# A change to a kernel

A Trainium2 kernel in raw Bass. Each change is traced through the code before it is run; then its result is given, and at the end why.

## The inputs

From the reference program:

~~~python
D_MODEL = 1024
BATCH = 1
SEQ = 256
DEPTH = 1
MEM_LEN = 256
RMS_EPS = 1e-6
SB_HEADS = 16
SB_HEAD_DIM = 64
SB_WIDTH = SB_HEADS * SB_HEAD_DIM
SB_BLOCK = 128
SSM_EXPAND = 2
SSM_INNER = SSM_EXPAND * D_MODEL
SSM_HEAD_DIM = 64
SSM_HEADS = SSM_INNER // SSM_HEAD_DIM
SSM_GROUPS = 4
SSM_STATE = 128
SSM_CONV = 4
SSM_CHUNK = 128
SSM_CONV_DIM = SSM_INNER + 2 * SSM_GROUPS * SSM_STATE
XA_HEADS = 4
XA_HEAD_DIM = D_MODEL // XA_HEADS
FFN_HIDDEN = ((8 * D_MODEL + 767) // 768) * 256
IN_SIZES = (SB_WIDTH, SB_WIDTH, SB_WIDTH, SSM_INNER, SSM_CONV_DIM, SSM_HEADS, D_MODEL, D_MODEL)
IN_WIDTH = 3 * SB_WIDTH + SSM_INNER + SSM_CONV_DIM + SSM_HEADS + 2 * D_MODEL
DEPTH_2 = 2
N_MIXERS = 3
HEAD_DIM = 64
N_MIX_HEADS = 12
MIX_WIDTH = N_MIX_HEADS * HEAD_DIM
N_MEM_HEADS = 4
MEM_WIDTH = N_MEM_HEADS * HEAD_DIM
OUT_WIDTH = MIX_WIDTH + MEM_WIDTH
Q_BLOCK = 128
MLA_Q_RANK = 256
MLA_KV_RANK = 128
MLA_NOPE_DIM = 64
MLA_ROPE_DIM = 32
MLA_V_DIM = 64
ROPE_THETA = 10000.0
def setup_inputs(seed=0):
    out = dict(first_inputs(seed))
    for name, value in second_inputs(seed + 1).items():
        if name != "x":
            out[name + "_2"] = value
    return out
def setup_inputs(seed=0):
    import zlib
    import numpy as np
    out = dict(_drawn_inputs(seed))
    spreads = {}
    factors = {'conv_b': 5.692,
     'g_ssm_norm': 3.977,
     'g_post_mix': 3.158,
     'g_pre_xa': 4.147,
     'g_mem': 2.731,
     'g_post_xa': 3.94,
     'g_pre_ffn': 3.745,
     'g_post_ffn': 5.345,
     'norm_mix_2': 3.481,
     'mem_norm_2': 8.0,
     'mem_q_gain_2': 8.0,
     'mem_k_gain_2': 8.0,
     'fox_q_gain_2': 8.0,
     'fox_k_gain_2': 8.0,
     'mla_qa_norm_2': 8.0,
     'mla_kva_norm_2': 5.242,
     'mla_q_gain_2': 8.0,
     'mla_k_gain_2': 8.0,
     'ffn_conv_b_2': 8.0}
    for name, (base, spread) in spreads.items():
        noise = np.random.default_rng([zlib.crc32(name.encode()), seed]).standard_normal(out[name].shape)
        drawn = base * np.exp(spread * noise) if base else spread * noise
        out[name] = jnp.asarray(drawn.astype(out[name].dtype))
    for name, factor in factors.items():
        out[name] = (out[name] * factor).astype(out[name].dtype)
    return out
~~~

## The kernel

This version passes the check below. Parts that the changes do not touch are left out, as marked.

~~~python
from contextlib import ExitStack
import math
import concourse.bass as bass
from concourse import mybir
F32 = mybir.dt.float32
F32R = mybir.dt.float32r
I32 = mybir.dt.int32
ALU = mybir.AluOpType
ACT = mybir.ActivationFunctionType
AX = mybir.AxisListType.X
P = 128
SEQ = 256
MT = SEQ // P
D = 1024
KD = D // P
# ... lines 16 to 26 left out
FFN = 2816
FT = FFN // P
# ... lines 29 to 65 left out
class Signal:
# ... lines 67 to 70 left out
    def at(self, *key):
        assert key not in self.counts, (self.name, key)
        self.n += 1
        self.counts[key] = self.n * self.unit
        return self.sem, self.unit
    def by(self, *key):
        return self.sem, self.unit if self.known is None else self.known[key]
class Kernel:
# ... lines 79 to 84 left out
    def memory(self):
        nc = self.nc
        self.top = -(-nc.sbuf_base // 64) * 64
        self.raw = self.sb("raw", [P, SLOTS, PIECE])
        self.w_hi = self.sb("w_hi", [P, SLOTS, PIECE], F32R)
# ... lines 90 to 95 stand in the diff
        self.res = self.sb("res", [P, MT, D])
        self.ident, self.ones, self.upto, self.beyond, self.neg_from, self.neg_ones, self.strict, self.causal = (
            self.sb(name, [P, P]) for name in ("ident", "ones", "upto", "beyond", "neg_from", "neg_ones", "strict", "causal"))
        self.half_neg = self.sb("half_neg", [P, 64])
        self.cols = self.sb("cols", [P, 5 * P])
        self.small = self.sb("small", [P, 16])
        self.diag_at = self.top
        self.diag = self.sb("diag", [P, 2, MT, P])
        self.squares = self.sb("squares", [P, 16])
        self.parts = self.sb("norm_parts", [P, 20])
        self.head_cols = self.sb("head_cols", [P, 16])
        self.bcast = self.sb("bcast", [P, 4, 32])
        self.inv_freq = self.sb("inv_freq", [P, 16])
        self.pos_i = self.sb("pos_i", [P, MT], I32)
        self.rotary = self.sb("rotary", [P, 2, MT, 16])
# ... lines 111 to 113 left out
        self.psum_a, self.psum_b, self.psum_c = (
            self.ctx.enter_context(nc.psum_tensor(n, [P, w], F32)) for n, w in (("psum_a", 1024), ("psum_b", 1024), ("psum_c", 2048)))
# ... lines 116 to 126 left out
        at = self.top
# ... lines 128 to 150 left out
        self.hid = [self.put(n, [P, 2, SEQ], o, F32R) for n, o in (("ffn_hidden_hi", at), ("ffn_hidden_lo", at + 2048))]
        self.pre = self.put("ffn_pre", [P, 2, 2, SEQ], at + 4096)
        self.h32 = self.put("ffn_h32", [P, 2, SEQ], at + 8192)
# ... lines 154 to 159 stand in the diff
        self.fm = self.put("fox_memory_q", [P, MT, MEM_W], at + 18528)
        self.qk_t = self.put("fox_qk_t", [P, 2, 2, SEQ], at + 20576)
        self.fprob = self.put("fox_prob", [P, 2, 2, 512], at + 24672)
# ... lines 163 to 168 left out
        self.k_mem_t = self.put("memory_k_t", [P, 2, SEQ], at + 38496)
# ... lines 170 to 173 left out
        self.k_mem_rows = self.put("memory_k_rows", [P, MT, MEM_W], y_lo_at + half)
# ... lines 175 to 193 left out
        self.top = at + 42240
    def sb(self, name, shape, dt=F32):
        tensor = self.nc.alloc_sbuf_tensor_at(name, shape, dt, offset=self.top)
        self.top += -(-4 * math.prod(shape[1:]) // 32) * 32
        return tensor
    def put(self, name, shape, offset, dt=F32):
        return self.nc.alloc_sbuf_tensor_at(name, shape, dt, offset=offset)
    def weights(self):
# ... lines 202 to 210 left out
        def halves(unit, mat, col, n=512, k0=0, first=0):
# ... lines 212 to 216 left out
        def ffn(tag, gu, dn):
# ... lines 218 to 265 left out
        for layer in range(2):
# ... lines 267 to 282 left out
        self.before = {name: UNITS[j - 2] for j, (name, _) in enumerate(UNITS) if j >= 2}
        self.col_of, at = {}, 0
# ... lines 285 to 289 left out
    def semaphores(self, known):
        def new(name, unit=1):
            s = Signal(self.nc, self.ctx, name, known, unit)
            self.signals.append(s)
            return s
# ... lines 295 to 311 left out
        self.dt_act, self.dt_dve, self.conv_act, self.conv_dve, self.conv_silu, self.xs_turned, self.xs_act, self.xs_dve = (
            new(n) for n in ("dt_act", "dt_dve", "conv_act", "conv_dve", "conv_silu", "xs_turned", "xs_act", "xs_dve"))
        self.cum_made, self.cum_exp = new("cum_made"), new("cum_exp")
        (self.ssd_rows, self.ssd_cb, self.ssd_bt, self.ssd_bn, self.ssd_xc, self.ssd_xd, self.ssd_cbm, self.ssd_state, self.ssd_state_in,
         self.ssd_off, self.ssd_skip, self.ssd_late, self.ssd_kept, self.ssd_seg, self.ssd_exp, self.ssd_decay, self.ssd_own,
         self.ssd_y) = (new("ssd_" + n) for n in (
             "rows", "cb", "bt", "bn", "xc", "xd", "cbm", "state", "state_in", "off", "skip", "late", "kept", "seg", "exp", "decay",
             "own", "y"))
        self.z_tanh, self.z_read, self.z_gated, self.z_sq, self.z_mean, self.z_root, self.z_norm, self.z_turned, self.z_hi, self.z_lo = (
            new("z_" + n) for n in ("tanh", "read", "gated", "sq", "mean", "root", "norm", "turned", "hi", "lo"))
        self.gate_made = new("gate_made")
        self.merge_made, self.merge_hi, self.merge_lo = (new("merge_" + n) for n in ("made", "hi", "lo"))
        self.rot_step, self.rot_made = new("rot_step"), new("rot_made")
        self.qk_in_v, self.rope_step_pool = new("sm_qk_in_v"), new("hd_rope_pool")
        (self.qk_turned, self.qk_in, self.scored, self.masked, self.peaked, self.peak_in, self.exped, self.inverse, self.normed,
# ... lines 327 to 334 stand in the diff
             "copy_act", "copy_dve", "sq", "sum", "mean", "root", "gate", "gate_act", "cum", "cum_hi", "cum_lo", "rope", "scaled", "p_in_v",
             "k_mem_turned", "k_mem_in", "fox_consts"))
        self.lat_sq, self.lat_mean, self.lat_root, self.k_r_in, self.q_rope_in, self.k_rope_in, self.up_made, self.up_act, self.up_dve, self.extra_in = (
            new(n) for n in ("lat_sq", "lat_mean", "lat_root", "k_r_in", "q_rope_in", "k_rope_in", "up_made", "up_act", "up_dve", "extra_in"))
# ... lines 339 to 352 left out
def tiles_of(x, c):
    return x.rearrange("p (c t) -> p c t", c=c)
def sync_program(k):
    sp = k.nc.sync
    for m, c in PARTS:
        sp.dma_start(k.res[:, m, part(c)], k.ins["x"][0, m * P:(m + 1) * P, part(c)]).then_inc(*k.x_in[m, c].at("x"))
    for p, (key, parts) in enumerate(k.pieces):
# ... lines 360 to 365 left out
def act_split(k, n=2):
    act = k.nc.scalar
    for p in range(k.act_split_at, min(k.act_split_at + n, len(k.pieces))):
        (key, parts), s = k.pieces[p], p % SLOTS
        size = parts[0][1] * parts[0][2]
        act.wait_ge(*k.arrived[s].by(*key, parts[-1][0]))
        if p >= SLOTS:
            act.wait_ge(*k.used.by(*k.pieces[p - SLOTS][0]))
        act.activation(k.w_hi[:, s, 0:size], k.raw[:, s, 0:size], ACT.Copy).then_inc(*k.rounded.at(*key))
    k.act_split_at += n
def dve_split(k, n=2):
    dve = k.nc.vector
    for p in range(k.dve_split_at, min(k.dve_split_at + n, len(k.pieces))):
        (key, parts), s = k.pieces[p], p % SLOTS
        size = parts[0][1] * parts[0][2]
        dve.wait_ge(*k.rounded.by(*key))
# ... lines 382 to 396 stand in the diff
    key, parts = k.pieces[p]
    n = parts[0][1] * parts[0][2] // 2
    return key, parts[-1][0], p % SLOTS, slice(n * h, n * h + n)
def act_split_half(k, h):
    act = k.nc.scalar
    key, last, s, at = half_of(k, k.act_split_at, h)
# ... lines 403 to 408 left out
    key, _, s, at = half_of(k, k.dve_split_at, h)
# ... lines 410 to 413 left out
def three(k, out_ap, l, r, start, stop):
    pe = k.nc.tensor
    pe.matmul(out_ap, l[0], r[0], start=start, stop=False, skip_group_check=True)
    pe.matmul(out_ap, l[0], r[1], start=False, stop=False, skip_group_check=True)
    return pe.matmul(out_ap, l[1], r[0], start=False, stop=stop, skip_group_check=True)
# ... lines 419 to 423 left out
    before, engines = k.before.get(unit, ("", ""))
# ... lines 425 to 429 left out
    pe, ps = k.nc.tensor, k.bank[unit]
# ... lines 431 to 433 left out
        for kt in range(4):
# ... lines 435 to 445 left out
def pe_natural_half(k, ps, key, act_in, n, half, after=None):
# ... lines 447 to 449 left out
    for kt in range(4):
# ... lines 451 to 460 left out
def act_copy_out(k, unit, dst, scale=1.0):
    act, ps = k.nc.scalar, k.bank[unit]
    act.wait_ge(*k.used.by(unit, 1))
    act.activation(dst, tiles_of(ps[:, 0:512], dst.shape[1]), ACT.Copy, scale=scale).then_inc(*k.out_act.at(unit))
def dve_copy_out(k, unit, dst, scale=1.0):
    dve, ps = k.nc.vector, k.bank[unit]
    dve.wait_ge(*k.used.by(unit, 1))
    dve.tensor_scalar(dst, tiles_of(ps[:, 512:1024], dst.shape[1]), scale, None, ALU.mult).then_inc(*k.out_dve.at(unit))
def act_norm(k, tag, src, which=0):
    at = 8 + 4 * which
    k.nc.scalar.activation(k.junk_rows[:, 0, :], src[:, 0, :], ACT.Square, accum_out=k.squares[:, at:at + 1]).then_inc(*k.norm_sq_act.at(tag))
def dve_norm_sums(k, tag, src, which=0):
    dve, at = k.nc.vector, 8 + 4 * which
# ... lines 474 to 480 left out
    pool, at = k.nc.gpsimd, 8 + 4 * which
# ... lines 482 to 484 left out
    dve, at = k.nc.vector, 8 + 4 * which
    dve.wait_ge(*k.norm_root.by(tag))
    dve.tensor_scalar(k.normed_rows[:, 1, :], src[:, 1, :], k.squares[:, at + 3:at + 4], None, ALU.mult).then_inc(*k.scaled_dve.at(tag))
def act_norm_scale(k, tag, src, which=0):
    act, at = k.nc.scalar, 8 + 4 * which
    act.wait_ge(*k.norm_root.by(tag))
    act.activation(k.normed_rows[:, 0, :], src[:, 0, :], ACT.Copy, scale=k.squares[:, at + 2:at + 3]).then_inc(*k.scaled_act.at(tag))
# ... lines 492 to 498 left out
        ps = quarter(k, j)
# ... lines 500 to 504 left out
def pe_turn_by(k, tag, src, diagonal, kd):
    pe = k.nc.tensor
    for j in range(kd):
        ps = quarter(k, j)
        for m in range(MT):
            mm = pe.matmul(ps[:, m * P:(m + 1) * P], src[:, m, j * P:(j + 1) * P], diagonal[:, m, :], start=m == 0, stop=True,
                           skip_group_check=True)
        mm.then_inc(*k.turned.at(tag, j))
def act_turn(k, tag, dst, gain, kd=KD, k_to=0, halves=()):
    act = k.nc.scalar
    for j in range(kd):
# ... lines 516 to 518 left out
        act.activation(dst[0][:, k_to + j, :], quarter(k, j), ACT.Copy,
                       scale=k.cols[:, gain + j:gain + j + 1]).then_inc(*k.hi_made.at(tag, j))
# ... lines 521 to 528 left out
def part(c):
# ... lines 530 to 555 left out
def act_norm_scales(k, tag):
    act = k.nc.scalar
    act.wait_ge(*k.norm_root.by(tag, 1))
    act.activation(k.normed_rows[:, 1, 512:1024], k.res[:, 1, 512:1024], ACT.Copy, scale=k.parts[:, 9:10]).then_inc(*k.scaled_act.at(tag))
def pe_turn_parts(k, tag, whole=True):
# ... lines 561 to 565 left out
    for j in range(4):
        pe.transpose(quarter(k, j)[:, P:2 * P], k.normed_rows[:, 1, j * P:(j + 1) * P], k.ident[:]).then_inc(*k.turned.at(tag, j))
# ... lines 568 to 630 left out
    act.activation(ps[1], ps[1], ACT.Square, accum_out=sums[1]).then_inc(*k.out_act.at(unit))
# ... lines 632 to 682 left out
        for at in range(0, P, ROPE):
# ... lines 684 to 707 left out
        mm = pe.transpose(ps[:, j * P:j * P + n], k.stage[0:n, j, :], k.ident[0:n, 0:n])
# ... lines 709 to 727 left out
        mm = pe.matmul(z[:, b, SEQ:384], k.k_t[r, j, P:SEQ], k.q_t[r, j, P:SEQ], start=False, stop=False, skip_group_check=True)
# ... lines 729 to 736 left out
        mm = pe.matmul(z[:, b, SEQ:384], k.neg_from[:], L[:, SEQ:384], start=False, stop=True, skip_group_check=True)
# ... lines 738 to 750 left out
def act_stick_softplus(k, j):
# ... lines 752 to 755 left out
    act.activation(L, L, ACT.Ln, bias=1.0).then_inc(*k.stick_ln.at(j))
# ... lines 757 to 812 left out
    pe, ps = k.nc.tensor, k.bank["att0"]
    pe.wait_ge(*k.split.by("att0", 1))
    w = piece_of(k, ("att0", 1), 4, 512)
    for kt in range(4):
# ... lines 817 to 868 left out
def act_gate_out(k, c):
    act, ps = k.nc.scalar, k.bank[f"ga{c}"]
    act.wait_ge(*k.used.by(f"ga{c}", 1))
    act.activation(k.merged[:, 4 * c:4 * c + 2, :], tiles_of(ps[:, 0:512], 2), ACT.Copy)
    act.activation(k.merged[:, 4 * c + 2:4 * c + 4, :], tiles_of(ps[:, 512:1024], 2), ACT.Copy).then_inc(*k.out_act.at(f"ga{c}"))
# ... lines 874 to 879 left out
def act_gate(k, unit, dst, c):
    act, ps = k.nc.scalar, k.bank[unit]
    act.wait_ge(*k.used.by(unit, 1))
    act.activation(dst[:, 4 * c:4 * c + 2, :], tiles_of(ps[:, 0:512], 2), ACT.Sigmoid)
    act.activation(dst[:, 4 * c + 2:4 * c + 4, :], tiles_of(ps[:, 512:1024], 2), ACT.Sigmoid).then_inc(*k.out_act.at(unit))
def dve_att(k, c):
    unit = f"att{c}"
    dve, ps = k.nc.vector, k.bank[unit]
# ... lines 888 to 893 left out
def act_dt(k):
# ... lines 895 to 901 left out
    act.activation(tmp, tmp, ACT.Ln, bias=1.0).then_inc(*k.dt_act.at("ln"))
def dve_dt(k):
    dve, ps = k.nc.vector, k.bank["dt"]
# ... lines 905 to 918 left out
    at = k.col_of[name] + tap * (XBC // P) + j
    return k.cols[:, at:at + 1]
def act_conv_first(k, unit, u, tile):
    act, ps = k.nc.scalar, k.bank[unit]
    act.wait_ge(*k.used.by(unit, 1))
    for j in range(4):
        t = act.activation(k.conv[:, u, j, :], ps[:, j * SEQ:(j + 1) * SEQ], ACT.Identity,
                           scale=conv_col(k, "conv_w", 3, tile + j), bias=conv_col(k, "conv_b", 0, tile + j))
        if j % 2:
            t.then_inc(*k.conv_act.at(unit, j // 2))
def act_conv_silu(k, unit, u, dst):
    act = k.nc.scalar
    for half in range(2):
        act.wait_ge(*k.out_dve.by(unit) if half else k.conv_dve.by(unit, 0, 3))
        act.activation(dst[:, 2 * half:2 * half + 2, :], k.conv[:, u, 2 * half:2 * half + 2, :], ACT.Silu).then_inc(*k.conv_silu.at(unit, half))
def dve_conv(k, unit, u, tile):
    dve, ps = k.nc.vector, k.bank[unit]
# ... lines 936 to 966 left out
def pe_cum(k):
# ... lines 968 to 971 left out
    pe.matmul(k.psum_c[:, 64:96], k.beyond[:], adt[:, 0, :], start=False, stop=True, skip_group_check=True).then_inc(*k.cum_made.at())
# ... lines 973 to 990 left out
        ps = k.bank[unit]
# ... lines 992 to 1025 left out
def pe_ssd_scores(k, g):
# ... lines 1027 to 1034 left out
    for c in range(MT):
        mm = pe.matmul(cb[:, P * c:P * c + P], k.b_t[:, g, P * c:P * c + P], k.c_t[:, g, P * c:P * c + P], start=c == 0, stop=True,
                       skip_group_check=True)
    mm.then_inc(*k.ssd_cb.at(g))
    pe.transpose(k.psum_b[:, 0:P], k.b_t[:, g, 0:P], k.ident[:]).then_inc(*k.ssd_bt.at(g))
# ... lines 1040 to 1045 left out
def pe_ssd_off(k, g):
# ... lines 1047 to 1049 left out
    pe.matmul(k.psum_b[:, 512:512 + GW], k.c_t[:, g, P:SEQ], k.state[:, :], start=True, stop=True).then_inc(*k.ssd_off.at(g))
def act_ssd_bn(k, g):
    act = k.nc.scalar
    act.wait_ge(*k.ssd_bt.by(g))
    act.activation(k.b_n[:, g % 2, :], k.psum_b[:, 0:P], ACT.Copy).then_inc(*k.ssd_bn.at(g))
def act_ssd_state(k, g):
# ... lines 1056 to 1059 left out
    act.activation(k.state[:, :], k.psum_b[:, 0:GW], ACT.Copy).then_inc(*k.ssd_state_in.at(g))
# ... lines 1061 to 1136 left out
        at = 512 * c + (4 * q + h) * SSM_HD
        mm = pe.matmul(k.psum_c[:, at:at + SSM_HD], k.rows[:, g % 2, 2 * c + q, h, :], k.xc[:, g % 2, c, 4 * q + h, :],
                       start=q == 0 and h == 0, stop=True, skip_group_check=True)
# ... lines 1140 to 1267 left out
def act_z_tanh(k, g):
# ... lines 1269 to 1272 left out
    for m in range(MT):
        act.activation(k.gated[:, u, m, :], k.bank[unit][:, 512 * m:512 * m + 512], ACT.Tanh, scale=0.5).then_inc(*k.z_tanh.at(g, m))
# ... lines 1275 to 1320 left out
    at = k.col_of["g_ssm_norm"] + g * 4 + j
    return [y[:, g * 4 + j, :] for y in k.Y], k.psum_c[:, 1024 * (g % 2) + j * SEQ:1024 * (g % 2) + (j + 1) * SEQ], k.cols[:, at:at + 1]
def act_z_turn(k, g):
    act = k.nc.scalar
    act.wait_ge(*k.z_turned.by(g))
    for j in range(4):
        (hi, _), src, gain = z_part(k, g, j)
        act.activation(hi, src, ACT.Copy, scale=gain).then_inc(*k.z_hi.at(g, j))
# ... lines 1329 to 1344 left out
        for kt in range(4):
# ... lines 1346 to 1349 left out
def dve_ssm_merge(k, c):
# ... lines 1351 to 1353 left out
    for j in range(2):
# ... lines 1355 to 1361 left out
        dve.tensor_tensor(k.X[1][:, tiles, :], g, k.X[0][:, tiles, :].bitcast(F32), ALU.subtract).then_inc(*k.merge_lo.at(c, j))
def act_ssm_merge(k, c):
    act = k.nc.scalar
    for j in range(2):
        tiles = slice(4 * c + 2 * j, 4 * c + 2 * j + 2)
        act.wait_ge(*k.merge_made.by(c, j, "sum"))
        act.activation(k.X[0][:, tiles, :], k.gate_s[:, tiles, :], ACT.Copy).then_inc(*k.merge_hi.at(c, j))
# ... lines 1369 to 1386 left out
        for part in two_pi:
# ... lines 1388 to 1411 left out
    for m, (lo, hi) in enumerate(row_parts(causal)):
# ... lines 1413 to 1419 left out
    for m, (lo, hi) in enumerate(row_parts(causal)):
        act.activation(prob[:, b, lo:hi], sc[:, lo:hi], ACT.Exp, bias=peak[:, b, m:m + 1],
                       accum_out=total[:, b, m:m + 1]).then_inc(*k.exped.at(i, b, m))
def dve_normalize(k, i, b, prob, total, causal):
# ... lines 1424 to 1427 left out
    for m, (lo, hi) in enumerate(row_parts(causal)):
        dve.tensor_scalar(prob[:, b, lo:hi], prob[:, b, lo:hi], total[:, b, m:m + 1], None, ALU.mult).then_inc(*k.normed.at(i, b, m))
def pe_turn_prob(k, i, b, prob, causal):
    pe, ps = k.nc.tensor, k.psum_c[:, 512 * b:512 * b + 512]
    pe.wait_ge(*k.normed.by(i, b, 1))
    for j, at in enumerate([0, P, SEQ] if causal else [0, SEQ, P, SEQ + P]):
        mm = pe.transpose(ps[:, j * P:(j + 1) * P], prob[:, b, at:at + P], k.ident[:])
# ... lines 1435 to 1447 left out
    pe, ps = k.nc.tensor, k.bank[unit]
    pe.wait_ge(*k.split.by(unit, half))
    w = piece_of(k, (unit, half), 4, 512)
    for kt in range(4):
# ... lines 1452 to 1478 left out
    pe, key = k.nc.tensor, ("xa", i)
# ... lines 1480 to 1515 left out
    kt = 4 * i + 2 * b
# ... lines 1517 to 1520 left out
        key = ("xa", i)
# ... lines 1522 to 1534 left out
def act_cross_out(k, i):
    act, key = k.nc.scalar, ("xa", i)
    for b in range(2):
        (hi, _), o = cross_out(k, i, b)
        act.wait_ge(*k.weighed.by(key, b))
        act.activation(hi, o, ACT.Copy).then_inc(*k.o_hi.at(key, b))
def dve_cross(k):
    for i in range(XA_HEADS // 2):
        key = ("xa", i)
# ... lines 1544 to 1553 left out
def dve_cross_out(k, i):
    dve, key = k.nc.vector, ("xa", i)
    for b in range(2):
        (hi, lo), o = cross_out(k, i, b)
        dve.wait_ge(*k.o_hi.by(key, b))
        dve.tensor_tensor(lo, o, hi.bitcast(F32), ALU.subtract).then_inc(*k.o_lo.at(key, b))
def ffn_ps(k, h):
    return (k.psum_a, k.psum_b)[h % 2]
def act_ffn_clear(k, tag):
    act = k.nc.scalar
    act.preload_act_table_set("silu_and_others")
    act.activation(k.zero[:], k.ones[:], ACT.Copy, scale=0.0).then_inc(*k.ffn_clear.at(tag))
def pe_ffn_clear(k, tag, norm):
    pe = k.nc.tensor
    pe.wait_ge(*k.ffn_clear.by(tag))
    pe.wait_ge(*k.lo_made.by(norm, KD - 1))
    for bank in range(4):
        mm = pe.matmul(k.psum_c[:, 512 * bank:512 * bank + 512], k.zero[:], k.X[0][:, 0:2, :].rearrange("p k t -> p (k t)"),
# ... lines 1572 to 1588 stand in the diff
    pe.wait_ge(*k.split.by(*key))
    w = [x[:, 0, :] for x in piece_of(k, key, 1, D)]
    pe.wait_ge(*k.ffn_lo.by(tag, h))
    for m in range(MT):
        for n in range(2):
            mm = three(k, k.psum_c[:, D * m + 512 * n:D * m + 512 * n + 512], [x[:, u, m * P:(m + 1) * P] for x in k.hid],
                       [x[:, 512 * n:512 * n + 512] for x in w], False, True)
            if h == FT - 1 and (m, n) != (1, 1):
                mm.then_inc(*k.part_made.at(tag, m, n))
    mm.then_inc(*k.used.at(*key))
def ffn_col(k, name, layer, tap, j, h):
    at = k.col_of[name] + (layer * 6 + tap * 2 + j if name == "ffn_conv_w_2" else layer * 2 + j) * FT + h
    return k.cols[:, at:at + 1]
# ... lines 1602 to 1637 stand in the diff
def pool_hidden(k, tag, h):
    pool, u = k.nc.gpsimd, h % 2
    pool.wait_ge(*k.ffn_h.by(tag, h))
    if h >= 2:
        pool.wait_ge(*k.used.by(tag, "dn", h - 2))
    pool.tensor_copy(k.hid[0][:, u, :], k.h32[:, u, :]).then_inc(*k.ffn_hi.at(tag, h))
def pe_ffn(k, tag, norm):
    pe_gate_up(k, tag, 0, norm)
    pe_ffn_clear(k, tag, norm)
    for h in range(1, FT):
        if tag == "ffn" and h == 4:
            pe_memory_keys(k)
        pe_gate_up(k, tag, h)
        if h < FT - 2:
            pe_down(k, tag, h - 1)
    for h in range(FT - 3, FT):
# ... lines 1654 to 1678 stand in the diff
            pool_memory_norm(k)
        pool_hidden(k, tag, h)
def act_head_sums(k, key, squares, x):
# ... lines 1682 to 1694 left out
def dve_out(k, layer):
    dve = k.nc.vector
    for m, c in PARTS:
        dve.wait_ge(*(k.used.by("out", layer, c, 0) if m else k.part_made.by("out", layer, m, c)))
        r = k.res[:, m, part(c)]
        dve.tensor_tensor(r, (k.psum_a, k.psum_b)[c][:, 512 * m:512 * m + 512], r, ALU.add).then_inc(*k.res_added.at("out", layer, m, c))
# ... lines 1701 to 1703 left out
        key = ("out", layer, c, 0)
        mm = three(k, (k.psum_a, k.psum_b)[c][:, 512 * m:512 * m + 512], [y[:, kt, m * P:(m + 1) * P] for y in k.Y],
                   [x[:, kt, :] for x in piece_of(k, key, 4, 512)], False, True)
        mm.then_inc(*(k.used.at(*key) if m else k.part_made.at("out", layer, m, c)))
def act_memory_norm(k):
# ... lines 1709 to 1716 left out
    act.activation(k.sel[:, :], k.ones[:, 0:HEADS], ACT.Copy, scale=0.0).then_inc(*k.fox_consts.at("clear"))
    act.wait_ge(*k.fox_consts.by("clear"))
    for at in (0, 32, 64, 96):
# ... lines 1720 to 1725 left out
def pool_memory_norm(k):
# ... lines 1727 to 1729 left out
    for m in range(MT):
        pool.tensor_tensor(split_heads(k.k_mem_rows[:, m, :], HD), split_heads(k.memory_kv[:, m, 0:MEM_W], HD),
                           k.memory_rstd[:, m, :].unsqueeze(2).to_broadcast([P, MEM_HEADS, HD]), ALU.mult).then_inc(*k.rows_scaled.at("mem_k", m))
def pe_memory_keys(k):
    pe = k.nc.tensor
    pe.wait_ge(*k.rows_scaled.by("mem_k", MT - 1))
    for j in range(2):
        for m in range(MT):
            at = 512 + SEQ * j + P * m
            mm = pe.transpose(k.psum_b[:, at:at + P], k.k_mem_rows[:, m, P * j:P * j + P], k.ident[:])
    mm.then_inc(*k.k_mem_turned.at())
def act_memory_keys(k):
    k.nc.scalar.wait_ge(*k.k_mem_turned.by())
    k.nc.scalar.activation(k.k_mem_t[:, :, :], tiles_of(k.psum_b[:, 512:1024], 2), ACT.Copy).then_inc(*k.k_mem_in.at())
def fox_rows(k, unit):
    if unit == "fmq":
        return k.fm, MEM_W, 3
    g = int(unit[2])
    return k.fq[:, :, g, :], 512, g
def act_fox_rows(k, unit, m):
    act, ps = k.nc.scalar, k.bank[unit]
# ... lines 1751 to 1759 left out
    dve, ps = k.nc.vector, k.bank[unit]
# ... lines 1761 to 1765 left out
    _, n, at = fox_rows(k, unit)
# ... lines 1767 to 1775 left out
    dst, n, at = fox_rows(k, unit)
# ... lines 1777 to 1792 left out
def act_fox_gate(k):
# ... lines 1794 to 1797 left out
    act.activation(tmp, tmp, ACT.Ln, bias=1.0).then_inc(*k.fox_gate_act.at("ln"))
# ... lines 1799 to 1816 left out
def pe_fox_cum(k):
    pe, ps, logf = k.nc.tensor, fox_turn_bank(k), k.gate[:, 0, :, :]
# ... lines 1819 to 1821 left out
    pe.matmul(ps[0:HEADS, P:SEQ], logf[:, 1, :], k.upto[:], start=False, stop=True, skip_group_check=True).then_inc(*k.fox_cum.at())
def act_fox_cum(k):
    act = k.nc.scalar
    act.activation(k.cum_rows[:, 0:P], k.ones[:, :], ACT.Copy, scale=0.0)
    act.activation(k.cum_rows[:, P:SEQ], k.ones[:, :], ACT.Copy, scale=0.0).then_inc(*k.fox_cum_hi.at("clear"))
    act.wait_ge(*k.fox_cum.by())
    act.wait_ge(*k.fox_cum_hi.by("clear"))
    for at in (0, 64):
# ... lines 1830 to 1834 left out
    for at in (32, 96):
# ... lines 1836 to 1841 left out
        self.n, self.i, self.u, self.memory = n, i, n % 2, i >= HEADS // 2
        self.key = ("fox", n)
        self.before = ("fox", n - 1)
# ... lines 1845 to 1866 left out
    pe, x, ps = k.nc.tensor, FoxPair(k, n), fox_turn_bank(k)
# ... lines 1868 to 1876 left out
def act_fox_turn(k, n):
    act, x = k.nc.scalar, FoxPair(k, n)
    act.wait_ge(*k.qk_turned.by(x.key))
    act.activation(x.queries, fox_turn_bank(k)[:, 0:SEQ], ACT.Copy, scale=x.gain).then_inc(*k.qk_in.at(x.key))
def dve_fox_turn(k, n):
    dve, x = k.nc.vector, FoxPair(k, n)
    dve.wait_ge(*k.qk_in.by(x.key))
    if x.memory:
        dve.wait_ge(*k.k_mem_in.by())
# ... lines 1886 to 1888 left out
def pe_fox_scores(k, n):
# ... lines 1890 to 1894 left out
    for m, (lo, hi) in enumerate(x.parts):
        for b in range(2):
            r = slice(64 * b, 64 * b + 64)
            mm = pe.matmul(x.score[b][:, lo:hi], x.queries[r, P * m:P * m + P], x.keys[r, 0:hi - lo], start=m == 0, stop=x.memory,
                           skip_group_check=True)
# ... lines 1900 to 1903 left out
    for lo, hi in x.parts:
# ... lines 1905 to 1909 left out
        for at in (0, SEQ):
            mm = pe.matmul(x.score[b][:, at:at + P], k.ident_r[:], k.causal_r[:], start=False, stop=True, skip_group_check=True)
        mm.then_inc(*k.scored.at(x.key, b))
def dve_fox_peaks(k, n):
    dve, x = k.nc.vector, FoxPair(k, n)
    for b in range(2):
        dve.wait_ge(*k.scored.by(x.key, b))
        for m, (lo, hi) in enumerate(x.parts):
            dve.tensor_reduce(k.fpeak[:, x.u, b, m:m + 1], x.score[b][:, lo:hi], AX, ALU.max, negate=True).then_inc(*k.peak_in.at(x.key, b, m))
# ... lines 1919 to 1924 left out
        for m, (lo, hi) in enumerate(x.parts):
            act.activation(x.prob[:, b, lo:hi], x.score[b][:, lo:hi], ACT.Exp, bias=k.fpeak[:, x.u, b, m:m + 1],
                           accum_out=k.ftotal[:, x.u, b, m:m + 1]).then_inc(*k.exped.at(x.key, b, m))
def dve_fox_normalize(k, n, pair=FoxPair):
    dve, x = k.nc.vector, pair(k, n)
    for b in range(2):
# ... lines 1931 to 1934 left out
        for m, (lo, hi) in enumerate(x.parts):
            dve.tensor_scalar(x.prob[:, b, lo:hi], x.prob[:, b, lo:hi], total[:, m:m + 1], None, ALU.mult).then_inc(*k.normed.at(x.key, b, m))
# ... lines 1937 to 1940 left out
        for j, at in enumerate([0, SEQ, P, SEQ + P] if x.memory else [0, P, SEQ]):
# ... lines 1942 to 1988 left out
def natural_tiles(k, ps, key, act_in, n, k0, nk, first, count, rounds=False, after=None):
# ... lines 1990 to 1993 left out
    for kt in range(nk):
# ... lines 1995 to 2006 left out
def pe_fox(k):
# ... lines 2008 to 2013 left out
    pe.wait_ge(*k.k_mem_in.by())
# ... lines 2015 to 2138 left out
def dve_fox(k):
# ... lines 2140 to 2165 left out
    dve_fox_normalize(k, 2)
    dve_fox_sums(k, "fu1")
# ... lines 2168 to 2203 stand in the diff
    dve_split(k, 1)
    dve_fox_turn_prob(k, 6)
    dve_fox_turn(k, 7)
# ... lines 2207 to 2217 stand in the diff
        pool_fox_rows(k, unit)
def lat_squares(k, m, at, n):
    return k.lat_sq_rows[:, m, at:at + n]
def act_lat_squares(k):
    act, ps, sums = k.nc.scalar, k.bank["mla0"], k.squares[:, 0:4]
    act.wait_ge(*k.used.by("mla0", 1))
    for j, (at, n) in enumerate(((0, Q_RANK), (Q_RANK, KV_RANK))):
# ... lines 2225 to 2228 left out
    at = Q_RANK + KV_RANK
# ... lines 2230 to 2243 left out
    act, ps, root = k.nc.scalar, k.bank["mla0"], k.squares[:, 4:8]
    act.wait_ge(*k.lat_root.by())
    for j, (at, n) in enumerate(((0, Q_RANK), (Q_RANK, KV_RANK))):
# ... lines 2247 to 2249 left out
    dve, ps, root = k.nc.vector, k.bank["mla0"], k.squares[:, 4:8]
    dve.wait_ge(*k.lat_root.by())
    for j, (at, n) in enumerate(((0, Q_RANK), (Q_RANK, KV_RANK))):
# ... lines 2253 to 2264 left out
def act_lat_hi(k, j):
    act, gain = k.nc.scalar, k.col_of["mla_qa_norm_2"] + j
    act.wait_ge(*k.turned.by("lat", j))
    act.activation(k.Y[0][:, KD + j, :], lat_turn_bank(k, j), ACT.Copy, scale=k.cols[:, gain:gain + 1]).then_inc(
# ... lines 2269 to 2302 left out
        for x, y, at, op in ((tmp[0], tmp[1], 0, ALU.subtract), (tmp[2], tmp[3], 16, ALU.add)):
# ... lines 2304 to 2308 left out
    ps = k.psum_a[:, :].rearrange("p (m n) -> p m n", m=MT)[:, :, 0:4 * QK]
# ... lines 2310 to 2370 left out
    act, ps = k.nc.scalar, k.psum_b
# ... lines 2372 to 2385 left out
        self.n, self.i, self.u, self.memory = n, i, n % 2, i >= HEADS // 2
        self.key = ("mla", n)
        self.before = ("mla", n - 1)
# ... lines 2389 to 2412 left out
    pe, ps = k.nc.tensor, fox_turn_bank(k)
    pe.wait_ge(*k.q_rope_in.by(g))
    pe.wait_ge(*k.k_rope_in.by(g))
    before = ("mla", 2 * g + 1)
# ... lines 2417 to 2423 left out
def act_lat_rope(k, g):
    act = k.nc.scalar
    act.wait_ge(*k.qk_turned.by("mla", "rope", g))
    act.activation(k.lat_rope_t[:, g % 2, 0, :], fox_turn_bank(k)[:, 0:SEQ], ACT.Copy, scale=k.head_cols[:, 13:14]).then_inc(
# ... lines 2428 to 2433 left out
    pe, x, ps = k.nc.tensor, LatPair(k, n), fox_turn_bank(k)
# ... lines 2435 to 2450 left out
def act_lat_turn_pair(k, n):
    act, x = k.nc.scalar, LatPair(k, n)
    act.wait_ge(*k.qk_turned.by(x.key))
    act.activation(x.queries, fox_turn_bank(k)[:, 0:SEQ], ACT.Copy, scale=x.gain).then_inc(*k.qk_in.at(x.key))
# ... lines 2455 to 2458 left out
def pe_lat_scores(k, n):
# ... lines 2460 to 2466 left out
    for m, (lo, hi) in enumerate(x.parts):
        for b in range(2):
            r = slice(64 * b, 64 * b + 64)
            mm = pe.matmul(x.score[b][:, lo:hi], x.queries[r, P * m:P * m + P], x.keys[r, 0:hi - lo], start=m == 0, stop=x.memory,
                           skip_group_check=True)
# ... lines 2472 to 2475 left out
    for m, (lo, hi) in enumerate(x.parts):
        for b in range(2):
            r = slice(64 * b + 32 * x.j, 64 * b + 32 * x.j + 32)
            pe.matmul(x.score[b][:, lo:hi], x.rope[0][r, P * m:P * m + P], x.rope[1][r, 0:hi - lo], start=False, stop=False,
                      skip_group_check=True)
    for b in range(2):
        for at in (0, SEQ):
# ... lines 2483 to 2489 left out
        for m, (lo, hi) in enumerate(x.parts):
# ... lines 2491 to 2502 left out
        for m, (lo, hi) in enumerate(x.parts):
# ... lines 2504 to 2533 left out
    pe, ps = k.nc.tensor, (k.psum_a, k.psum_b)[c]
# ... lines 2535 to 2653 left out
def dve_mla(k):
# ... lines 2655 to 2658 left out
    dve_split(k, 1)
    dve_rope_keys(k)
    dve_lat_memory(k)
# ... lines 2662 to 2673 stand in the diff
    dve_up_keys(k, 0)
    dve_fox_normalize(k, 1, LatPair)
    dve_lat_rope(k, 0)
    dve_fox_turn_prob(k, 1, LatPair)
    dve_lat_turn_pair(k, 2)
    dve_up_queries(k, 1)
# ... lines 2680 to 2730 stand in the diff
    pool_lat_root(k)
    pool_head_root(k, "mla_mem", k.mem_rstd[:, :, :])
    for g in range(3):
# ... lines 2734 to 2737 left out
def tensor_program(k):
    pe, A, B = k.nc.tensor, k.psum_a, k.psum_b
    pe.wait_ge(*k.first_rows.by("g_pre_mix", 0))
    pe.wait_ge(*k.masks.by("ident"))
# ... lines 2742 to 2801 left out
def scalar_program(k):
# ... lines 2803 to 2915 left out
    for m, c in PARTS:
        act.wait_ge(*k.res_added.by("ffn1", m, c))
        act.dma_start(k.out[0, m * P:(m + 1) * P, part(c)], k.res[:, m, part(c)]).then_inc(*k.stored.at(m, c))
    act.wait_ge(*k.stored.by(MT - 1, 1))
def vector_program(k):
# ... lines 2921 to 2942 left out
    for c, a, b in GAIN_PRODUCTS:
        dve.tensor_tensor(k.head_cols[:, c:c + 1], k.head_cols[:, a:a + 1], k.head_cols[:, b:b + 1],
                          ALU.mult).then_inc(*k.scaled_gains.at(c, "both"))
# ... lines 2946 to 3023 left out
    dve.wait_ge(*k.gain_in.by("ffn"))
# ... lines 3025 to 3040 left out
def gpsimd_program(k):
# ... lines 3042 to 3057 left out
    pool.dma_start(k.ffn_gain[:, :], ins["g_post_ffn"][0].partition_broadcast(P)).then_inc(*k.gain_in.at("ffn"))
# ... lines 3059 to 3089 left out
~~~

## The check

Each version is built for the chip and then run in the instruction-level simulator with its race detector on. The run must end, and the outputs must be finite and agree with the reference within bounds. A version can fail by a data race, a semaphore race, a deadlock, NaN or inf, wrong values, a read of memory that it has not written, or a refusal by the build. The simulator fills memory that was never written with NaN and refuses most reads of bytes that still belong to an earlier tile. The race detector takes semaphore waits and drains, with what follows from them, as order. Queue order serves between TensorE's matmuls and transposes, except in the row-tile case below; on another engine it does not order a compute instruction's write after an earlier compute instruction's read, whatever the distance. It also counts as data races, when nothing orders them, two engines on one PSUM bank and 32-partition quadrant, reads included; two matmuls from different row tiles of one tiling mode into one bank and quadrant; and two Pool instructions in which different Q7 cores both read or both write the same 16 partitions, the cores being counted from each operand's start partition. A wait on an engine's compute instruction covers its earlier compute instructions. Most reads of SBUF or PSUM bytes last written under another tensor's name are refused, padding included.

## Change 1, to the kernel above

~~~diff
--- before.py
+++ after.py
@@ -90,6 +90,7 @@
         self.w_lo = self.sb("w_lo", [P, SLOTS, PIECE], F32R)
         self.X = [self.sb(n, [P, KD, SEQ], F32R) for n in ("x_hi", "x_lo")]
         x_lo_at = self.top - 4 * KD * SEQ
+        self.X_both = self.put("x_both", [P, 2, KD, SEQ], self.top - 8 * KD * SEQ, F32R)
         y_hi_at = self.top
         self.Y = [self.sb(n, [P, 2 * KD, SEQ], F32R) for n in ("y_hi", "y_lo")]
         y_lo_at = self.top - 8 * KD * SEQ
@@ -154,6 +155,7 @@
         self.zero = self.put("ffn_zero", [P, P], at + 10240, F32R)
         self.ffn_out = self.put("ffn_out", [P, MT, D], at + 10752)
         self.ffn_gain = self.put("ffn_gain", [P, D], at + 18944)
+        self.both = self.put("ffn_both", [P, 2, 2, SEQ], at + 23040)
         self.fq = self.put("fox_rows", [P, MT, 3, 512], at)
         self.fv = self.put("fox_values", [P, MT, 512], at + 12288)
         self.ft = self.put("fox_tail", [P, MT, FOX_TAIL], at + 16384)
@@ -327,8 +329,8 @@
          self.p_turned, self.p_in, self.weighed, self.o_hi, self.o_lo) = (new("sm_" + n) for n in (
              "qk_turned", "qk_in", "scored", "masked", "peaked", "peak_in", "exped", "inverse", "normed", "p_turned", "p_in", "weighed",
              "o_hi", "o_lo"))
-        (self.ffn_clear, self.ffn_zero, self.ffn_pre, self.ffn_tap, self.ffn_silu, self.ffn_free, self.ffn_h, self.ffn_hi, self.ffn_lo) = (
-            new("ffn_" + n) for n in ("clear", "zeroed", "pre", "tap", "silu", "free", "h", "hi", "lo"))
+        (self.ffn_clear, self.ffn_zero, self.ffn_copy, self.ffn_both, self.ffn_pre, self.ffn_tap, self.ffn_silu, self.ffn_free, self.ffn_h, self.ffn_hi, self.ffn_lo) = (
+            new("ffn_" + n) for n in ("clear", "zeroed", "copy", "both", "pre", "tap", "silu", "free", "h", "hi", "lo"))
         (self.head_copy_act, self.head_copy_dve, self.head_sq, self.head_sum, self.head_mean, self.head_root, self.fox_gate, self.fox_gate_act,
          self.fox_cum, self.fox_cum_hi, self.fox_cum_lo, self.rope_step, self.rows_scaled, self.p_in_v, self.k_mem_turned, self.k_mem_in,
          self.fox_consts) = (new("hd_" + n) for n in (
@@ -382,15 +384,15 @@
         dve.tensor_tensor(k.w_lo[:, s, 0:size], k.raw[:, s, 0:size], k.w_hi[:, s, 0:size].bitcast(F32),
                           ALU.subtract).then_inc(*k.split.at(*key))
     k.dve_split_at += n
-def dve_split_third(k, j):
+def dve_split_part(k, j, of):
     dve, s = k.nc.vector, k.dve_split_at % SLOTS
     key, parts = k.pieces[k.dve_split_at]
     n = parts[0][1] * parts[0][2]
-    at = slice(n * j // 3, n * (j + 1) // 3)
+    at = slice(n * j // of, n * (j + 1) // of)
     if j == 0:
         dve.wait_ge(*k.rounded.by(*key))
     t = dve.tensor_tensor(k.w_lo[:, s, at], k.raw[:, s, at], k.w_hi[:, s, at].bitcast(F32), ALU.subtract)
-    if j == 2:
+    if j == of - 1:
         t.then_inc(*k.split.at(*key))
         k.dve_split_at += 1
 def half_of(k, p, h):
@@ -1572,17 +1574,19 @@
                        start=True, stop=False, skip_group_check=True)
     mm.then_inc(*k.ffn_zero.at(tag))
 def pe_gate_up(k, tag, h, after=None):
-    pe, ps, key = k.nc.tensor, ffn_ps(k, h)[:, 0:512], (tag, "gu", h)
+    pe, ps, key = k.nc.tensor, ffn_ps(k, h), (tag, "gu", h)
     pe.wait_ge(*k.split.by(*key))
     w = piece_of(k, key, KD, SEQ)
     if h >= 2:
-        pe.wait_ge(*(k.ffn_h if tag == "ffn" else k.ffn_free).by(tag, h - 2))
+        pe.wait_ge(*k.ffn_both.by(tag, h - 2, 1))
     for kt in range(KD):
         if after:
             pe.wait_ge(*k.lo_made.by(after, kt))
         for j in range(2):
-            mm = three(k, ps[:, j * SEQ:(j + 1) * SEQ], [x[:, kt, j * P:(j + 1) * P] for x in w], [x[:, kt, :] for x in k.X],
-                       kt == 0 and j == 0, kt == KD - 1)
+            hi, lo = (x[:, kt, j * P:(j + 1) * P] for x in w)
+            pe.matmul(ps[:, 512 * j:512 * j + 512].rearrange("p (n t) -> p n t", n=2), hi, k.X_both[:, :, kt, :], start=kt == 0,
+                      stop=False, skip_group_check=True)
+            mm = pe.matmul(ps[:, 512 * j:512 * j + SEQ], lo, k.X[0][:, kt, :], start=False, stop=kt == KD - 1, skip_group_check=True)
     mm.then_inc(*k.used.at(*key))
 def pe_down(k, tag, h):
     pe, u, key = k.nc.tensor, h % 2, (tag, "dn", h)
@@ -1602,36 +1606,49 @@
 def act_hidden(k, tag, h, layer):
     act, u, ps = k.nc.scalar, h % 2, ffn_ps(k, h)
     act.wait_ge(*k.used.by(tag, "gu", h))
-    if layer is None:
-        if h >= 2:
-            act.wait_ge(*k.ffn_h.by(tag, h - 2))
-        act.activation(k.pre[:, u, 0, :], ps[:, 0:SEQ], ACT.Silu).then_inc(*k.ffn_pre.at(tag, h))
-        return
     if h >= 2:
         act.wait_ge(*k.ffn_h.by(tag, h - 2))
     for j in range(2):
-        t = act.activation(k.pre[:, u, j, :], ps[:, j * SEQ:(j + 1) * SEQ], ACT.Identity,
+        act.activation(k.both[:, u, j, :], ps[:, 512 * j + SEQ:512 * j + 512], ACT.Copy).then_inc(*k.ffn_copy.at(tag, h, j))
+    if layer is None:
+        act.wait_ge(*k.ffn_both.by(tag, h, 0))
+        act.activation(k.pre[:, u, 0, :], k.both[:, u, 0, :], ACT.Silu).then_inc(*k.ffn_pre.at(tag, h))
+        return
+    for j in range(2):
+        act.wait_ge(*k.ffn_both.by(tag, h, j))
+        t = act.activation(k.pre[:, u, j, :], k.both[:, u, j, :], ACT.Identity,
                            scale=ffn_col(k, "ffn_conv_w_2", layer, 2, j, h), bias=ffn_col(k, "ffn_conv_b_2", layer, 0, j, h))
     t.then_inc(*k.ffn_pre.at(tag, h))
     act.wait_ge(*k.ffn_free.by(tag, h))
     act.activation(k.pre[:, u, 0, :], k.pre[:, u, 0, :], ACT.Silu).then_inc(*k.ffn_silu.at(tag, h))
 def dve_hidden(k, tag, h, layer):
     dve, u, ps = k.nc.vector, h % 2, ffn_ps(k, h)
+    halves = h not in (FT - 3, FT - 1)
+    for j in range(2):
+        dve.wait_ge(*k.ffn_copy.by(tag, h, j))
+        dve.tensor_tensor(k.both[:, u, j, :], ps[:, 512 * j:512 * j + SEQ], k.both[:, u, j, :], ALU.add).then_inc(*k.ffn_both.at(tag, h, j))
+    if halves:
+        dve_split_part(k, 0, 2)
     dve.wait_ge(*k.ffn_pre.by(tag, h))
     if layer is None:
-        dve.tensor_tensor(k.h32[:, u, :], ps[:, SEQ:2 * SEQ], k.pre[:, u, 0, :], ALU.mult).then_inc(*k.ffn_h.at(tag, h))
+        dve.wait_ge(*k.ffn_both.by(tag, h, 1))
+        dve.tensor_tensor(k.h32[:, u, :], k.both[:, u, 1, :], k.pre[:, u, 0, :], ALU.mult).then_inc(*k.ffn_h.at(tag, h))
     else:
         for d in (1, 2):
             for j in range(2):
-                t = dve.scalar_tensor_tensor(out=k.pre[:, u, j, d:], in0=ps[:, j * SEQ:(j + 1) * SEQ - d],
+                t = dve.scalar_tensor_tensor(out=k.pre[:, u, j, d:], in0=k.both[:, u, j, :SEQ - d],
                                              scalar=ffn_col(k, "ffn_conv_w_2", layer, 2 - d, j, h), in1=k.pre[:, u, j, d:],
                                              op0=ALU.mult, op1=ALU.add)
             if d == 1:
                 t.then_inc(*k.ffn_tap.at(tag, h))
                 dve.wait_ge(*k.ffn_tap.by(tag, h))
         t.then_inc(*k.ffn_free.at(tag, h))
+        if halves:
+            dve_split_part(k, 1, 2)
         dve.wait_ge(*k.ffn_silu.by(tag, h))
         dve.tensor_tensor(k.h32[:, u, :], k.pre[:, u, 0, :], k.pre[:, u, 1, :], ALU.mult).then_inc(*k.ffn_h.at(tag, h))
+    if halves and layer is None:
+        dve_split_part(k, 1, 2)
     dve.wait_ge(*k.ffn_hi.by(tag, h))
     dve.wait_ge(*k.ffn_h.by(tag, h))
     dve.tensor_tensor(k.hid[1][:, u, :], k.h32[:, u, :], k.hid[0][:, u, :].bitcast(F32), ALU.subtract).then_inc(*k.ffn_lo.at(tag, h))
@@ -1654,25 +1671,21 @@
         pe_down(k, tag, h)
 def act_ffn(k, tag, layer):
     act_ffn_clear(k, tag)
-    act_split(k, 1)
-    act_hidden(k, tag, 0, layer)
-    for h in range(1, FT):
+    for h in range(FT):
         if layer is None and h == 2:
             act_memory_norm(k)
         if layer is None and h == 6:
             act_memory_keys(k)
         act_split(k, 2 if h < FT - 1 else 1)
         act_hidden(k, tag, h, layer)
-    act_split(k, 1)
 def dve_ffn(k, tag, layer):
     dve_split(k, 1)
-    dve_hidden(k, tag, 0, layer)
-    for h in range(1, FT):
+    for h in range(FT):
         if layer is None and h == 2:
             dve_memory_norm(k)
-        dve_split(k, 2 if h < FT - 1 else 1)
         dve_hidden(k, tag, h, layer)
-    dve_split(k, 1)
+        if h < FT - 1:
+            dve_split(k, 1 if h != FT - 3 else 2)
 def pool_ffn(k, tag):
     for h in range(FT):
         if tag == "ffn" and h == 2:
@@ -2168,36 +2181,36 @@
     dve_split(k, 1)
     dve_fox_turn_prob(k, 2)
     dve_fox_turn(k, 3)
-    dve_split_third(k, 0)
+    dve_split_part(k, 0, 3)
     dve_fox_out(k, 2)
-    dve_split_third(k, 1)
-    dve_split_third(k, 2)
+    dve_split_part(k, 1, 3)
+    dve_split_part(k, 2, 3)
     dve_fox_peaks(k, 3)
     dve_fox_normalize(k, 3)
-    dve_split_third(k, 0)
-    dve_split_third(k, 1)
+    dve_split_part(k, 0, 3)
+    dve_split_part(k, 1, 3)
     dve_fox_turn_prob(k, 3)
     dve_fox_turn(k, 4)
     dve_fox_rows(k, "fu2")
     dve_fox_out(k, 3)
-    dve_split_third(k, 2)
+    dve_split_part(k, 2, 3)
     dve_fox_peaks(k, 4)
     dve_fox_normalize(k, 4)
     dve_fox_sums(k, "fu2")
-    dve_split_third(k, 0)
+    dve_split_part(k, 0, 3)
     dve_fox_turn_prob(k, 4)
     dve_fox_turn(k, 5)
-    dve_split_third(k, 1)
-    dve_split_third(k, 2)
+    dve_split_part(k, 1, 3)
+    dve_split_part(k, 2, 3)
     dve_fox_values(k, "fv0", k.fv, 512)
     dve_fox_out(k, 4)
     dve_fox_peaks(k, 5)
     dve_fox_normalize(k, 5)
-    dve_split_third(k, 0)
+    dve_split_part(k, 0, 3)
     dve_fox_turn_prob(k, 5)
     dve_fox_turn(k, 6)
-    dve_split_third(k, 1)
-    dve_split_third(k, 2)
+    dve_split_part(k, 1, 3)
+    dve_split_part(k, 2, 3)
     dve_fox_out(k, 5)
     dve_fox_peaks(k, 6)
     dve_fox_normalize(k, 6)
@@ -2207,11 +2220,11 @@
     dve_fox_out(k, 6)
     dve_fox_peaks(k, 7)
     dve_fox_normalize(k, 7)
-    dve_split_third(k, 0)
+    dve_split_part(k, 0, 3)
     dve_fox_turn_prob(k, 7)
-    dve_split_third(k, 1)
+    dve_split_part(k, 1, 3)
     dve_fox_out(k, 7)
-    dve_split_third(k, 2)
+    dve_split_part(k, 2, 3)
     dve_split(k, 1)
 def pool_fox(k):
     for unit in ("fmq", "fu0", "fu1", "fu2"):
@@ -2662,12 +2675,12 @@
     dve_lat_lo(k, 0)
     dve_lat_lo(k, 1)
     dve_lat_lo(k, 2)
-    dve_split_third(k, 0)
+    dve_split_part(k, 0, 3)
     dve_lat_peaks(k, 0)
     dve_fox_normalize(k, 0, LatPair)
     dve_up_queries(k, 0)
     dve_fox_turn_prob(k, 0, LatPair)
-    dve_split_third(k, 1)
+    dve_split_part(k, 1, 3)
     dve_up_means(k, 0)
     dve_fox_out(k, 0, LatPair)
     dve_lat_peaks(k, 1)
@@ -2680,51 +2693,51 @@
     dve_up_means(k, 1)
     dve_fox_out(k, 1, LatPair)
     dve_lat_peaks(k, 2)
-    dve_split_third(k, 2)
+    dve_split_part(k, 2, 3)
     dve_up_keys(k, 1)
     dve_fox_normalize(k, 2, LatPair)
     dve_fox_turn_prob(k, 2, LatPair)
     dve_lat_turn_pair(k, 3)
-    dve_split_third(k, 0)
+    dve_split_part(k, 0, 3)
     dve_up_queries(k, 2)
     dve_up_means(k, 2)
     dve_fox_out(k, 2, LatPair)
-    dve_split_third(k, 1)
+    dve_split_part(k, 1, 3)
     dve_lat_peaks(k, 3)
     dve_fox_normalize(k, 3, LatPair)
     dve_lat_rope(k, 1)
     dve_up_keys(k, 2)
     dve_fox_turn_prob(k, 3, LatPair)
     dve_lat_turn_pair(k, 4)
-    dve_split_third(k, 2)
+    dve_split_part(k, 2, 3)
     dve_fox_out(k, 3, LatPair)
-    dve_split_third(k, 0)
+    dve_split_part(k, 0, 3)
     dve_lat_peaks(k, 4)
     dve_fox_normalize(k, 4, LatPair)
-    dve_split_third(k, 1)
+    dve_split_part(k, 1, 3)
     dve_fox_turn_prob(k, 4, LatPair)
     dve_lat_turn_pair(k, 5)
-    dve_split_third(k, 2)
+    dve_split_part(k, 2, 3)
     dve_fox_out(k, 4, LatPair)
-    dve_split_third(k, 0)
+    dve_split_part(k, 0, 3)
     dve_lat_peaks(k, 5)
     dve_fox_normalize(k, 5, LatPair)
     dve_lat_rope(k, 2)
     dve_fox_turn_prob(k, 5, LatPair)
     dve_lat_turn_pair(k, 6)
-    dve_split_third(k, 1)
+    dve_split_part(k, 1, 3)
     dve_fox_out(k, 5, LatPair)
-    dve_split_third(k, 2)
+    dve_split_part(k, 2, 3)
     dve_lat_peaks(k, 6)
     dve_fox_normalize(k, 6, LatPair)
     dve_fox_turn_prob(k, 6, LatPair)
     dve_lat_turn_pair(k, 7)
-    dve_split_third(k, 0)
+    dve_split_part(k, 0, 3)
     dve_fox_out(k, 6, LatPair)
-    dve_split_third(k, 1)
+    dve_split_part(k, 1, 3)
     dve_lat_peaks(k, 7)
     dve_fox_normalize(k, 7, LatPair)
-    dve_split_third(k, 2)
+    dve_split_part(k, 2, 3)
     dve_fox_turn_prob(k, 7, LatPair)
     dve_fox_out(k, 7, LatPair)
 def pool_mla(k):
~~~

### Trace

1. The diff, in order.
 - `memory`: adds `x_both`, `[P, 2, KD, SEQ]` F32R, at `self.top - 8 * KD * SEQ`, and `ffn_both`, `[P, 2, 2, SEQ]`, at `at + 23040`.
 - `semaphores`: adds `ffn_copy` and `ffn_both`.
 - `dve_split_third(k, j)` becomes `dve_split_part(k, j, of)`.
 - `pe_gate_up`: uses the whole of `ffn_ps(k, h)`, two banks instead of one; its moving operand becomes `k.X_both[:, :, kt, :]`; its wait at h >= 2 becomes `ffn_both(tag, h - 2, 1)`.
 - `act_hidden` and `dve_hidden`: Act copies the second half of each bank into `k.both`, DVE adds the first half, and later steps read `k.both`.
 - `act_ffn` and `dve_ffn`: splits are redistributed.
 - `dve_fox` and `dve_mla`: calls are renamed with `of=3`.

2. Renamed split calls. With `of=3`, `slice(n * j // of, n * (j + 1) // of)` and `if j == of - 1` give the old thirds and the old increment at j = 2. These hunks change nothing.

3. Split counts, with FT = 2816 / 128 = 22.
 - Act before: 1 + 20·2 + 1 + 1 = 43. Act after: 21·2 + 1 = 43.
 - DVE before: 43. DVE after: 1 at the start, one piece in two halves for each h outside {19, 21} (20), and after h = 0..20 one each with two at h = 19 (22), again 43.
 - Does DVE demand a piece that Act has not rounded? At trip h the halves take piece 2h+2 of the run, and Act has issued 2h+2 before `act_hidden(h)`. At h = 20, DVE has used 1 + 39 + 2 = 42 with the halves, and Act has issued 42. The counts agree. Act's second split now comes before `act_hidden(0)`; its slot wait depends on `SLOTS`, whose line is left out.

4. Space and legality.
 - `ffn_both` takes 2·2·256·4 = 4096 bytes, from `at + 23040` to `at + 27136`, below `at + 42240`. `ffn_gain` ends at 18944 + 4096 = 23040, so the two touch without overlap. `fox_prob` overlaps it, but belongs to another phase.
 - The new matmul streams 2·256 = 512 columns and writes `ps[:, 512 * j:512 * j + 512]`, 2048 bytes, one bank. The Trainium skill's PSUM page limits a matmul output to one bank, and this keeps to it.
 - The groups for j = 0 and j = 1 lie in different banks, so `start=kt == 0` for each j clears only its own bank. The second matmul accumulates on columns whose bits the first has set. The sums are hi·hi + lo·hi in the first half and hi·lo in the second, which the DVE addition joins.

5. Order inside the new hidden path.
 - Act's copy for j reads bank j and increments `ffn_copy`; DVE waits for it before reading that bank. While DVE reads bank 0, Act may read bank 1, a different bank. The suspicion of an Act/DVE collision closes on `dve.wait_ge(*k.ffn_copy.by(tag, h, j))`.
 - Act's Silu or Identity waits for `ffn_both` before reading `k.both`. Slot u is rewritten at h + 2 after `ffn_h(tag, h)`, which follows all readers.
 - PE at h + 2 waits for `ffn_both(tag, h, 1)`, which covers both DVE reads and, through `ffn_copy`, both Act reads.

6. Who writes the bytes of `x_both`, under that name, before the first read?
 - Each X tensor takes 8·256·4 = 8192 bytes. At the new line `self.top` is just past `x_lo`, so `x_both` starts 16384 bytes earlier, exactly at `x_hi`, and covers `x_hi` then `x_lo`. `[:, 0, kt, :]` is `x_hi[:, kt, :]` and `[:, 1, kt, :]` is `x_lo[:, kt, :]`, so the addresses are as intended.
 - The writers shown write through `k.X`: `act_ssm_merge` writes `k.X[0][:, tiles, :]`, `dve_ssm_merge` writes `k.X[1][:, tiles, :]`, and `act_turn` writes `dst[0][:, k_to + j, :]`. The diff keeps `self.X` as tensors `x_hi` and `x_lo`, and adds no write through `X_both`.
 - The passing `pe_ffn_clear` reads `k.X[0][:, 0:2, :]` after `lo_made(norm, KD - 1)`, so the FFN's input bytes are last written under `x_hi`. The changed `pe_gate_up` itself also reads `k.X[0][:, kt, :]`.
 - The stated check refuses most reads of bytes last written under another tensor's name. At h = 0, kt = 0, the first matmul reads `k.X_both[:, :, 0, :]`, bytes owned by `x_hi` and `x_lo`. No semaphore changes that ownership. Even an unseen write under `x_both` would leave the reads through `k.X[0]` on the wrong name. This fails on every schedule, at the first gate/up matmul of the first FFN.

7. Other users of the newly occupied banks. `pe_memory_keys` runs at h = 4 of tag "ffn" and transposes into `k.psum_b[:, 512:1024]`.
 - Before, gate/up used only columns 0..511 of `psum_b`. Now `pe_gate_up(3)` fills columns 512..1023, which Act's copy at j = 1 and DVE's addition for h = 3 must read.
 - `pe_memory_keys` waits only for `rows_scaled("mem_k", MT - 1)`; the wait for `ffn_both(tag, 3, 1)` comes only with `pe_gate_up(5)`. Between them PE waits `ffn_both(tag, 2, 1)` in gate/up 4, after the transposes. Nothing printed orders the transposes after the h = 3 reads.
 - `pe_gate_up(5)` then writes the same bank, while `act_memory_keys` copies it out only in trip h = 6, after `act_hidden(5)`, which itself waits for gate/up 5. The memory keys are therefore overwritten before their copy. This is a second fault: a PSUM race, and wrong keys besides.

8. Weighing. The fault of step 6 is met at h = 0 and is certain; the conflict of step 7 arises at h = 3 to 6, later on the same PE queue. The forecast is a refused read of `x_both` bytes that belong to `x_hi` and `x_lo`. If aliased reads were let through, the `psum_b` race would fail the version instead.

Verdict before the run: it reads memory that it has not written, or goes out of bounds (chance of passing: 3 in 100).

### Result

The version read memory that it had not written, or went out of bounds.

~~~text
RuntimeError: Attempt to read data for sbuf tensor x_both_54 (id: 11) accessed memory that's potentially conflicting with
  - x_hi_52 (line 198, 
~~~

## Trying a fix

Step 6 found this fault: the message refuses a read of `x_both_54` (id 11) whose bytes `x_hi_52` owns; its list is cut after that entry. A repair that keeps `k.X_both` as the moving operand needs one name for both halves. Step 7's `psum_b` conflict is hidden behind it and is mended too, in both directions.

~~~diff
--- before.py
+++ after.py
@@ -89,7 +89,7 @@
         self.w_hi = self.sb("w_hi", [P, SLOTS, PIECE], F32R)
         self.w_lo = self.sb("w_lo", [P, SLOTS, PIECE], F32R)
-        self.X = [self.sb(n, [P, KD, SEQ], F32R) for n in ("x_hi", "x_lo")]
+        self.X_both = self.sb("x_both", [P, 2, KD, SEQ], F32R)
+        self.X = [self.X_both[:, n, :, :] for n in range(2)]
         x_lo_at = self.top - 4 * KD * SEQ
-        self.X_both = self.put("x_both", [P, 2, KD, SEQ], self.top - 8 * KD * SEQ, F32R)
         y_hi_at = self.top
         self.Y = [self.sb(n, [P, 2 * KD, SEQ], F32R) for n in ("y_hi", "y_lo")]
@@ -1580,4 +1580,6 @@
     if h >= 2:
         pe.wait_ge(*k.ffn_both.by(tag, h - 2, 1))
+    if tag == "ffn" and h == 5:
+        pe.wait_ge(*k.k_mem_in.by())
     for kt in range(KD):
         if after:
@@ -1675,5 +1677,5 @@
         if layer is None and h == 2:
             act_memory_norm(k)
-        if layer is None and h == 6:
+        if layer is None and h == 5:
             act_memory_keys(k)
         act_split(k, 2 if h < FT - 1 else 1)
@@ -1746,4 +1748,5 @@
 def pe_memory_keys(k):
     pe = k.nc.tensor
+    pe.wait_ge(*k.ffn_both.by("ffn", 3, 1))
     pe.wait_ge(*k.rows_scaled.by("mem_k", MT - 1))
     for j in range(2):
~~~

Writers and readers of both halves now share `x_both`, at unchanged addresses and total. The transposes follow the h = 3 reads, and gate/up 5 follows the key copy; that copy moves to trip 5, ahead of `act_hidden(5)`, so the new wait closes no cycle. Left-out lines carry the risk: one may need `k.X` entries to be tensors, use another upper bank, or hold live data under `ffn_both`. Passing is likelier than not. Chance of passing: 76 in 100.

The patched version passed the check.

The pass confirms that the patched version runs clean in the check; it was not run on a chip. The one-tensor hunk keeps addresses and data and mends only the name, while the `psum_b` hunks add order that the program needs, though no run tested them alone. The patch orders more than the data needs: gate/up 4, which uses `psum_a`, now queues behind `ffn_both("ffn", 3, 1)`. By the code, calling `pe_memory_keys` just before gate/up 5, which needs that count anyway, would spare gate/up 4 that wait; this was not run.

## Why change 1 failed

The deciding rule comes from the stated check: most reads of bytes last written under another tensor's name are refused. By the code, a chip would read the intended bytes here; only the checker objects. Before the change the operand was read through `k.X`, the name it was written under, and gate/up left the upper bank of `psum_b` to the memory keys.

The trace in hindsight. Step 6 decided it, from the byte range and the absence of a printed writer under the new name. The split counts of step 3 recount to 43 on both engines, with 42 at h = 20.

The failing run settles the alias question only. Step 7's second fault was not run alone; by the code it would harm a chip too. The patched version closes it with two waits and an earlier key copy, and passes, so the run agrees with step 7 without proving it.

Step 3 left the slot wait open, since the line that sets `SLOTS` is left out. The patched version keeps the redistributed splits and ends its run, so that wait closes no cycle.

To carry over. When a change reads two adjacent tensors through a new overlapping allocation, check under which name the bytes were last written; and when it widens a PSUM use to a second bank, check who else uses that bank.
